# A change to a kernel

A Trainium2 kernel in raw Bass. Each change is traced through the code before it is run; then its result is given, and at the end why.

## The inputs

From the reference program:

~~~python
D_MODEL = 1024
BATCH = 1
SEQ = 512
DEPTH = 1
CHUNK = 64
Q_BLOCK = 128
HEAD_DIM = 64
H_FOX = 8
H_CHK = 8
W_FOX = H_FOX * HEAD_DIM
W_CHK = H_CHK * HEAD_DIM
LEFT_CHUNKS = 8
MAX_REL = 128
N_REL = 2 * MAX_REL + 1
N_BRANCH = 2
D_FF = 4 * D_MODEL
EPS = 1e-6
NEG = -1e30
N_IN = 3 * W_FOX + H_FOX + 3 * W_CHK + N_BRANCH * D_MODEL
SPLITS = tuple(np.cumsum([W_FOX, W_FOX, W_FOX, H_FOX, W_CHK, W_CHK, W_CHK]).tolist())
DEPTH_2 = 2
N_EVEN = (DEPTH_2 + 1) // 2
N_ODD = DEPTH_2 // 2
DN_ALPHA = (2.0 * DEPTH_2) ** 0.25
DN_BETA = (8.0 * DEPTH_2) ** -0.25
LN_EPS = 1e-5
RMS_EPS = 1e-6
GLA_HEADS = 4
GLA_DK = 64
GLA_DV = 128
GLA_GATE_RANK = 16
GLA_TAU = 16.0
GLA_QK = GLA_HEADS * GLA_DK
GLA_V = GLA_HEADS * GLA_DV
GLA_SPLITS = (GLA_QK, GLA_QK, GLA_V, GLA_V, GLA_GATE_RANK)
GLA_IN = sum(GLA_SPLITS)
GLA_OFFSETS = tuple(int(o) for o in np.cumsum(GLA_SPLITS)[:-1])
RW_HEADS = 8
RW_N = 64
RW_W = RW_HEADS * RW_N
RW_DECAY_RANK = 64
RW_A_RANK = 64
RW_GATE_RANK = 160
def setup_inputs(seed=0):
    out = dict(first_inputs(seed))
    for name, value in second_inputs(seed + 1).items():
        if name != "x":
            out[name + "_2"] = value
    return out
def setup_inputs(seed=0):
    import zlib
    import numpy as np
    out = dict(_drawn_inputs(seed))
    spreads = {}
    factors = {'norm1': 7.732,
     'norm2': 3.188,
     'gla_gate_b_2': 7.721,
     'gla_norm_g_2': 8.0,
     'rwkv_w2_2': 2.979,
     'rwkv_a0_2': 8.0,
     'rwkv_k_k_2': 8.0,
     'rwkv_k_a_2': 8.0,
     'rwkv_r_k_2': 3.261,
     'rwkv_ln_g_2': 8.0,
     'rwkv_ln_b_2': 8.0,
     'mla_q_norm_g_2': 8.0,
     'mla_w_q_b_2': 3.131,
     'mla_kv_norm_g_2': 8.0}
    for name, (base, spread) in spreads.items():
        noise = np.random.default_rng([zlib.crc32(name.encode()), seed]).standard_normal(out[name].shape)
        drawn = base * np.exp(spread * noise) if base else spread * noise
        out[name] = __import__('jax').numpy.asarray(drawn.astype(out[name].dtype))
    for name, factor in factors.items():
        out[name] = (out[name] * factor).astype(out[name].dtype)
    return out
~~~

## The kernel

This version passes the check below. Parts that the changes do not touch are left out, as marked.

~~~python
import math
from contextlib import ExitStack
import numpy as np
import concourse.bass as bass
from concourse import mybir
F32 = mybir.dt.float32
F32R = mybir.dt.float32r
BF16 = mybir.dt.bfloat16
I32 = mybir.dt.int32
ACT = mybir.ActivationFunctionType
ALU = mybir.AluOpType
AX = mybir.AxisListType
P = 128
T = 512
D = 1024
KD = D // P
# ... lines 17 to 24 left out
DN_ALPHA = 4.0 ** 0.25
GLA_IN, RW_IN = 1552, 1824
MAX_REL = 128
class Signal:
    def __init__(self, sem):
        self.sem, self.base = sem, 0
    def at(self, n):
        return self.sem, n + self.base
class Chain:
    def __init__(self, eng, signal, before=0):
        self.eng, self.counter, self.before, self.n = eng, signal, before, 0
# ... lines 36 to 39 left out
class Core:
    def __init__(self, nc, ctx):
        self.nc, self.ctx, self.counters, self.stage_no = nc, ctx, {}, 0
    def sb(self, ctx, name, shape, dtype=F32, side="left"):
# ... lines 44 to 48 left out
    def sig(self, name):
        if name not in self.counters:
            self.counters[name] = Signal(self.ctx.enter_context(self.nc.semaphore(name)))
        return self.counters[name]
# ... lines 53 to 56 left out
def spread(ap, count, axis=1):
# ... lines 58 to 63 left out
def constants_stage(core, A):
    nc, ctx = core.nc, core.ctx
    core.x = core.sb(ctx, "x", [P, KD, T])
    core.ident = core.sb(ctx, "ident", [P, P])
    core.ident16 = core.sb(ctx, "ident16", [P, P], BF16)
    core.ones = core.sb(ctx, "ones", [P, P])
    core.mean_ones = core.sb(ctx, "mean_ones", [P, P])
    core.head_ones = core.sb(ctx, "head_ones", [P, P])
    core.head_ident = core.sb(ctx, "head_ident", [P, HD])
    core.causal_mask = core.sb(ctx, "causal_mask", [P, P], BF16)
    core.chunk_mask = core.sb(ctx, "chunk_mask", [P, P], BF16)
    core.tri = core.sb(ctx, "tri", [P, 3, P])
    core.in_chunk = core.sb(ctx, "in_chunk", [P, CPT, HD])
    core.scan_keep = core.sb(ctx, "scan_keep", [P, T])
    core.pick_pair_head = core.sb(ctx, "pick_pair_head", [P, 4, P])
# ... lines 79 to 89 left out
    places, at = [], 0
    for name, src in vectors:
# ... lines 92 to 97 left out
    core.vec = core.sb(ctx, "vec", [P, row_tiles * P])
    core.v = {name: core.vec[:, at:at + n] for name, _, at, n in places}
    with ExitStack() as c:
# ... lines 101 to 173 left out
        def _(e):
            e.wait_ge(*turned.at(1))
            e.activation(core.vec[:, :], bank[0][:, 0:row_tiles * P], ACT.Copy).then_inc(copied.sem, 1)
            for k in range(KD):
                e.wait_ge(*turned.at(k + 2))
                e.activation(core.x[:, k, :], bank[(k + 1) % 2][:, :], ACT.Copy).then_inc(copied.sem, 1)
    core.ended(**COUNT_FROM)
    core.ended(loaded_x=16, loaded_rows=16 * len(places), masks=core.n_masks, rows_zero=1,
               turned=KD + 1, copied=KD + 1)
def activations(core, ctx):
    core.AH = core.sb(ctx, "act_hi", [P, KD, T], F32R)
    core.AL = core.sb(ctx, "act_lo", [P, KD, T], F32R)
class Span:
    def __init__(self, signal, n):
        self.sem, self.before = signal.sem, signal.base
        signal.base += n
    def at(self, n):
        return self.sem, n + self.before
class Part:
    def __init__(self, g, kt, tiles, pieces):
        self.g, self.kt, self.tiles, self.pieces, self.n = g, kt, tiles, pieces, kt * tiles * P
        assert self.n <= KD * P
class Weights:
    LOADS = 3
    def __init__(self, core, ctx):
        self.parts, self.arrivals, self.issued = [], [0] * self.LOADS, 0
        self.raw = [core.sb(ctx, f"w32_{n}", [P, KD * P]) for n in range(self.LOADS)]
        self.landed = [core.sig(f"w_landed{n}") for n in range(self.LOADS)]
        self.hi, self.lo, self.used = core.sig("w_hi_ready"), core.sig("w_lo_ready"), core.sig("w_used")
# ... lines 203 to 208 left out
    def load(self, e, g):
        part, slot = self.parts[g], g % self.LOADS
        if g >= self.LOADS:
            e.wait_ge(*self.lo.at(g - self.LOADS + 1))
        for k0, kt, at, width, src in part.pieces:
            t, col = divmod(at, P)
            first = t * part.kt * P
# ... lines 216 to 222 left out
class Job:
    def __init__(self, weights, name, tiles, kt, pieces, group=1):
        self.name, self.tiles, self.kt, self.group = name, tiles, kt, group
        self.parts = [weights.add(kt, min(group, tiles - u), pieces(u)) for u in range(0, tiles, group)]
    def bind(self, operand, ready, epilogue):
        self.operand, self.ready, self.epilogue = operand, ready, epilogue
# ... lines 229 to 232 left out
HALVES = (slice(0, T // 2), slice(T // 2, T))
EDGE = 4
class Sub:
    def __init__(self, job, u, cols, starts_part, ends_part, group=1):
        self.job, self.u, self.cols, self.starts_part, self.ends_part = job, u, cols, starts_part, ends_part
        self.part, self.t, self.group = job.parts[u // job.group], u % job.group, group
class Gemm:
    SLOTS, BANKS = 5, 6
    def __init__(self, core, ctx, jobs, norms=(), first_parts=SLOTS):
        self.core, self.ctx, self.weights, self.jobs, self.early = core, ctx, core.weights, jobs, first_parts
        self.w_hi = [core.sb(ctx, f"w_hi{r}", [P, KD * P], F32R) for r in range(self.SLOTS)]
        self.w_lo = [core.sb(ctx, f"w_lo{r}", [P, KD * P], F32R) for r in range(self.SLOTS)]
        self.first, self.end = jobs[0].parts[0].g, jobs[-1].parts[-1].g + 1
        self.subs = []
        tiles = [(j, u) for j in jobs for u in range(j.tiles)]
        starts = {j.name: next(n for n, tile in enumerate(tiles) if tile[0] is j) for j in jobs}
        starts["end"] = len(tiles)
        self.edges = {}
        n = 0
        while n < len(tiles):
            behind = next((name for name in norms if starts[name] == n + EDGE), None)
            ahead = next((name for name in norms if starts[name] == n), None)
            if behind or ahead:
                self.edges[behind or ahead, "tail" if behind else "head"] = len(self.subs)
                for h in range(2):
                    for i in range(EDGE):
                        group = 1 if behind else (EDGE, 2)[h] if i == 0 else 0 if i < (EDGE, 2)[h] else 1
                        self.subs.append(Sub(*tiles[n + i], HALVES[h], h == 0, h == 1, group))
                n += EDGE
            else:
                j, u = tiles[n]
                self.subs.append(Sub(j, u, WHOLE, u % j.group == 0, u % j.group == j.group - 1 or u == j.tiles - 1))
                n += 1
        self.bank = [core.ps(ctx, f"acc{r}", [P, T]) for r in range(self.BANKS)]
        partial, made, made_act, acts, dves, found = 0, 0, 0, 0, 0, {}
        for n, s in enumerate(self.subs):
            s.n, s.acc = n, self.bank[n % self.BANKS][:, s.cols]
            found[s.job, s.u, s.cols.start, s.cols.stop] = s
            s.partner = found.get((s.job, s.u - 1, s.cols.start, s.cols.stop))
            if s.ends_part:
                s.part.ended_by = n
            else:
                partial += 1
                s.partial = partial
            epilogue = s.job.epilogue
            made += epilogue.DVE_STEPS[s.u % 2]
            made_act += epilogue.ACT_STEPS
            acts, dves = acts + epilogue.ACT_TAKES[s.u % 2], dves + epilogue.DVE_TAKES[s.u % 2]
            s.made, s.made_act, s.acts, s.dves = made, made_act, acts, dves
        self.partial = Span(core.sig("g_partial"), partial)
        self.act, self.dve = Span(core.sig("g_act"), acts), Span(core.sig("g_dve"), dves)
        self.made, self.made_act = Span(core.sig("g_made_dve"), made), Span(core.sig("g_made_act"), made_act)
# ... lines 285 to 306 left out
    def split_high(self, e, part):
# ... lines 308 to 311 left out
        e.activation(self.w_hi[self.slot(part)][:, 0:part.n], w.raw[part.g % w.LOADS][:, 0:part.n], ACT.Copy)\
         .then_inc(w.hi.sem, 1)
    def split_low(self, e, part):
        w = self.weights
        e.wait_ge(*w.hi.at(part.g + 1))
        e.tensor_tensor(self.w_lo[self.slot(part)][:, 0:part.n], w.raw[part.g % w.LOADS][:, 0:part.n],
                        self.w_hi[self.slot(part)][:, 0:part.n].bitcast(F32), ALU.subtract).then_inc(w.lo.sem, 1)
    def multiply(self, e, group, between):
        w = self.weights
        kt = group[0].job.kt
        for k in range(kt):
            between(group[0].n + len(group) * k / kt, group[0].n + len(group) * (k + 1) / kt)
            for s in group:
                j, slot = s.job, self.slot(s.part)
                if k == 0:
# ... lines 327 to 329 left out
                    if s.starts_part:
                        e.wait_ge(*w.lo.at(s.part.g + 1))
                j.ready(e, s, k)
                hi, lo = (x[:, s.cols] for x in j.operand(s, k))
# ... lines 334 to 336 left out
                last = e.matmul(s.acc, self.w_lo[slot][:, at], hi, start=False, stop=(k == kt - 1))
                if k == kt - 1:
                    last.then_inc(w.used.sem if s.ends_part else self.partial.sem, 1)
    def run(self, *hooks):
# ... lines 341 to 343 left out
        def _(e):
            w.loads_before(e, self.end + w.LOADS)
# ... lines 346 to 386 left out
def always(e, s, k):
# ... lines 388 to 394 left out
class Keep(Epilogue):
    DVE_TAKES = (0, 0)
    def __init__(self, dst, func=None):
        self.dst, self.func = dst, func or ACT.Copy
# ... lines 399 to 407 left out
class KeepShifted(Epilogue):
    DVE_STEPS = (1, 1)
    def __init__(self, dst, share, diff):
        self.dst, self.share, self.diff = dst, share, diff
    def emptied(self, g, s):
        return g.act_of(s)
    def scalar(self, e, g, s):
        e.wait_ge(*g.finished(s))
        e.activation(self.dst(s.u), s.acc, ACT.Copy).then_inc(g.act.sem, 1)
    def vector(self, e, g, s):
        x, diff = self.dst(s.u), self.diff[:, s.n % 2, :]
        e.wait_ge(*g.act_of(s))
        g.dve_through(e, s.n - 2)
        e.tensor_scalar(diff[:, 0:1], x[:, 0:1], -1.0, None, ALU.mult)
        e.tensor_tensor(diff[:, 1:T], x[:, 0:T - 1], x[:, 1:T], ALU.subtract).then_inc(g.made.sem, 1)
        e.wait_ge(*g.made.at(s.made))
        e.scalar_tensor_tensor(out=x, in0=diff, scalar=self.share[:, s.u:s.u + 1], in1=x, op0=ALU.mult, op1=ALU.add)\
# ... lines 425 to 437 stand in the diff
    DVE_STEPS, ACT_STEPS = (1, 1), 1
    def __init__(self, r, y, high, low):
        self.r, self.y, self.high, self.low = r, y, high, low
    def emptied(self, g, s):
        return g.made_act.at(s.made_act)
    def scalar(self, e, g, s):
        r = self.r[:, s.n % 2, s.cols]
# ... lines 445 to 448 left out
        e.activation(self.high(s.u)[:, s.cols], r, ACT.Square).then_inc(g.act.sem, 1)
    def vector(self, e, g, s):
# ... lines 451 to 456 left out
        e.tensor_tensor(self.low(s.u)[:, s.cols], y, self.high(s.u)[:, s.cols].bitcast(F32), ALU.subtract)\
         .then_inc(g.dve.sem, 1)
class SiluTimes(Epilogue):
    DVE_STEPS, DVE_TAKES = (0, 1), (0, 1)
    def __init__(self, gate, y, high, low):
        self.gate, self.y, self.high, self.low = gate, y, high, low
    def emptied(self, g, s):
        return g.made.at(s.made) if s.u % 2 else g.act_of(s)
    def scalar(self, e, g, s):
# ... lines 466 to 470 left out
        else:
            e.wait_ge(*g.made.at(s.made))
            e.activation(self.high(i)[:, s.cols], self.y[:, i % 2, s.cols], ACT.Copy).then_inc(g.act.sem, 1)
    def vector(self, e, g, s):
# ... lines 475 to 483 left out
        e.tensor_tensor(self.low(i)[:, s.cols], y, self.high(i)[:, s.cols].bitcast(F32), ALU.subtract)\
         .then_inc(g.dve.sem, 1)
class GatedSum(Epilogue):
    DVE_STEPS, ACT_TAKES = (0, 2), (0, 1)
    def __init__(self, gates, y, high, low):
        self.gates, self.y, self.high, self.low = gates, y, high, low
    def emptied(self, g, s):
        return g.made.at(s.made - 1) if s.u % 2 else g.dve_of(s)
    def scalar(self, e, g, s):
        if s.u % 2:
            e.wait_ge(*g.made.at(s.made))
            e.activation(self.high(s.u // 2), self.gates[:, s.u // 2, :], ACT.Copy).then_inc(g.act.sem, 1)
    def vector(self, e, g, s):
        i = s.u // 2
        first, second, y = self.gates[:, i, :], self.gates[:, i + KD, :], self.y[:, i % 2, :]
        e.wait_ge(*g.finished(s))
        if s.u % 2 == 0:
            e.tensor_tensor(first, first, s.acc, ALU.mult).then_inc(g.dve.sem, 1)
# ... lines 502 to 506 left out
        e.tensor_tensor(first, first, y, ALU.add).then_inc(g.made.sem, 1)
        e.wait_ge(*g.act_of(s))
        e.tensor_tensor(self.low(i), first, self.high(i).bitcast(F32), ALU.subtract).then_inc(g.dve.sem, 1)
class Lead:
    def __init__(self, core, src, high, low, after=(-1,) * KD):
        self.src, self.high, self.low, self.after = src, high, low, after
        self.hi, self.lo = Span(core.sig("lead_hi"), len(after)), Span(core.sig("lead_lo"), len(after))
    def scalar_after(self, e, n):
        for k, after in enumerate(self.after):
            if after == n:
                e.activation(self.high(k), self.src(k), ACT.Copy).then_inc(self.hi.sem, 1)
    def vector_after(self, e, n):
        for k, after in enumerate(self.after):
            if after == n:
                e.wait_ge(*self.hi.at(k + 1))
                e.tensor_tensor(self.low(k), self.src(k), self.high(k).bitcast(F32), ALU.subtract)\
                 .then_inc(self.lo.sem, 1)
    def tensor(self, e, a, b):
        return
    def gpsimd(self, e):
        return
    def wait(self, e, k):
        e.wait_ge(*self.lo.at(k + 1))
class Square:
# ... lines 531 to 542 stand in the diff
        self.quarter = self.width // 4
        self.squared, self.summed = Span(core.sig("norm_squared"), len(squares)), Span(core.sig("norm_summed"), len(squares))
        self.levelled, self.inverted = Span(core.sig("norm_level"), H), Span(core.sig("norm_var"), H)
        self.early = H == 2 and any(q.cols == WHOLE for q in squares)
# ... lines 547 to 553 stand in the diff
        place = 0
        for i, q in enumerate(squares):
            q.n, width = i, q.cols.stop - q.cols.start
            place = -(-place // width) * width
            q.at = place % self.RING
            place += width
            over = [p for p in squares[:i] if p.at < q.at + width and q.at < p.at + p.cols.stop - p.cols.start]
            q.over = over[-1] if over else None
            q.both = H == 2 and q.cols == WHOLE
        for q in squares:
            together = [p.n for p in squares if (p.both, p.cols) == (q.both, q.cols)]
            q.opens, q.closes = q.n == together[0], q.n == together[-1]
        self.first_of = [min(q.n for q in squares if q.h == h) for h in range(H)]
        self.last_of = [max(q.n for q in squares if q.h == h) for h in range(H)]
# ... lines 568 to 571 left out
    def sums_of(self, h):
        bank, at = (self.core.stat_bank[h], T // 2) if self.H == 2 else (self.core.stat_bank[1], 0)
        return bank[:, at:at + self.quarter]
    def root_of(self, h):
        return self.core.stat_bank[h][:, 0:self.width]
    def early_sums(self):
        return self.core.stat_bank[0][:, T // 2 + P:T // 2 + 2 * P]
    def out(self, h, k):
        if self.in_place:
            return self.src(k)[:, self.spans[h]]
        return self.core.norm_y[:, (h * self.n + k) % 4, 0:self.width]
    def lo_at(self, h, k):
        i = (h * self.n + k) // 2 + 1
        return self.lo_pool.at(i) if k % 2 else self.lo.at(i)
    def take_sum(self, e, q):
# ... lines 587 to 589 left out
        squares = self.squares_of(q)
        for t in range(4):
            rows = slice(32 * t, 32 * t + 32)
            if q.both:
                src = squares.rearrange("p (h t q) -> p h t q", h=2, t=4)[:, :, t, :]
                out = self.early_sums()[rows, :].rearrange("p (h q) -> p h q", h=2)
            else:
                src = squares[:, t * self.quarter:(t + 1) * self.quarter]
# ... lines 598 to 600 left out
    def spread_root(self, e, h):
# ... lines 602 to 605 left out
        last.then_inc(self.spread.sem, 1)
    def tensor(self, e, a, b):
        for h in range(self.H):
            for q in self.squares:
                if q.h == h and a <= q.before < b:
                    self.take_sum(e, q)
            if a <= self.root_before[h] < b:
                self.spread_root(e, h)
    def wait(self, e, s, k):
        for h, reader in enumerate(self.readers):
            if s.n == reader:
                e.wait_ge(*self.lo_at(h, k))
    def level(self, e, h):
        e.wait_ge(*self.summed.at(self.last_of[h] + 1))
        sums, level, at = self.sums_of(h), self.stat_of(h, 0), h * self.quarter
        if self.early:
            e.tensor_scalar(level, self.early_sums()[:, at:at + self.quarter], self.eps * self.features, None,
                            ALU.add).then_inc(self.added.sem, 1)
            e.wait_ge(*self.added.at(h + 1))
            e.tensor_tensor(level, level, sums, ALU.add).then_inc(self.levelled.sem, 1)
        else:
            e.tensor_scalar(level, sums, 1.0 / self.features, self.eps, ALU.mult, ALU.add).then_inc(self.levelled.sem, 1)
        e.wait_ge(*self.levelled.at(h + 1))
        e.reciprocal(self.stat_of(h, 1), self.stat_of(h, 0)).then_inc(self.inverted.sem, 1)
# ... lines 630 to 648 stand in the diff
        for h in range(self.H):
# ... lines 650 to 662 stand in the diff
        return self.ready(q.k, q.h) if self.ready else None
# ... lines 664 to 670 stand in the diff
                    if q.over:
                        e.wait_ge(*self.summed.at(q.over.n + 1))
                    elif self.free:
                        e.wait_ge(*self.free)
                    e.activation(self.squares_of(q), self.src(q.k)[:, q.cols], ACT.Square).then_inc(self.squared.sem, 1)
            if n == self.level_after[h]:
# ... lines 677 to 706 stand in the diff
        for k in range(1, EDGE):
            e.wait_ge(*self.ready(k, 1))
            if k > 1:
                e.wait_ge(*self.totalled.at(k - 1))
# ... lines 711 to 728 stand in the diff
            e.wait_ge(*self.centred.at((q.h + 1) * self.n))
        super().take_sum(e, q)
    def begin(self, e, h, n):
        if n == self.centre_after[h]:
            e.wait_ge(*self.meant.at(h + 1))
            for k in range(self.n):
                x = self.src(k)[:, HALVES[h]]
# ... lines 736 to 742 stand in the diff
            return core.sb(ctx, name, shape)
        at += math.prod(shape[1:]) * 4
# ... lines 745 to 752 stand in the diff
def operand_of(high, low, at=0):
    return lambda s, k: (high[:, at + k, :], low[:, at + k, :])
def behind(core, gemm, name, before, **kinds):
    tail = gemm.edges[name, "tail"]
    head = gemm.edges.get((name, "head"), len(gemm.subs))
    a, b = tail + EDGE - 1, tail + 2 * EDGE - 1
    found = dict(ready=lambda k, h: before.epilogue.there(gemm, gemm.sub_of(before, k, h)), readers=(head, head + EDGE))
    if name != "end":
        found |= dict(high=tile_of(core.AH), low=tile_of(core.AL))
    return tail, head, a, b, found | kinds
def rms_between(core, g, name, before, g_vec, in_place):
# ... lines 764 to 779 stand in the diff
PAIRS = OCT // 2
S_SLOTS, P_SLOTS = 3, 4
WINDOW = 2 * P
def wide_operands(core, ctx):
    return [core.sb(ctx, s, [P, 2, QUAD, T]) for s in ("q_now", "k_now")]
def attention_stage(core, iterations, q, k, v, out, scale, mask=None, near=None, rope=None, placed=None):
    nc = core.nc
    all_links = PAIRS
    wide = rope or placed
    with ExitStack() as c:
        if wide:
            qs, ks = placed or wide_operands(core, c)
# ... lines 792 to 834 left out
        def _(e):
# ... lines 836 to 854 left out
            def scores(it, n):
# ... lines 856 to 866 left out
                if near is None:
# ... lines 868 to 954 left out
        def _(e):
            def stage_q(it, quad):
                e.wait_ge(*scored.at(it * UNITS + (16 * quad - 16)))
                if wide:
                    for j in range(2):
                        last = e.activation(qs[0:HD, quad, j:QUAD:2, :], q(it * 2 + quad)[HD * j:HD * j + HD], ACT.Copy,
                                            scale=scale)
# ... lines 962 to 981 left out
            def copy_v(it, r):
                e.wait_ge(*v_turned.at(it * PAIRS + (r + 1)))
                e.activation(v_tok[:, r // 2, r % 2, :, :], flip[:, :, :], ACT.Copy).then_inc(v_ready.sem, 1)
# ... lines 985 to 1007 left out
def forget_stage(core, fa, forget_bias, qs, ks):
    nc, H = core.nc, 8
    with ExitStack() as c:
# ... lines 1011 to 1018 left out
        spread, kept, own, act_own = core.sig("f_spread"), core.sig("f_kept"), core.sig("f_chain"), core.sig("f_act_chain")
# ... lines 1020 to 1048 left out
        def _(e):
            e.wait_ge(*mag_ready.at(1))
            Chain(e, act_own).link(e.activation(mag[:, :], mag[:, :], ACT.Exp, scale=-1.0))
            e.activation(soft[:, :], mag[:, :], ACT.Ln, bias=1.0).then_inc(soft_ready.sem, 1)
            for h in range(H):
                e.wait_ge(*spread.at(h + 1))
                e.activation(ks[HD:wide, h // QUAD, h % QUAD, :], bank[h % 2][HD:wide, :], ACT.Copy).then_inc(kept.sem, 1)
        @block.tensor
        def _(e):
            e.wait_ge(*picked.at(3))
            e.wait_ge(*cum_ready.at(1))
            for h in range(H):
                if h >= 2:
                    e.wait_ge(*kept.at(h - 1))
                e.matmul(bank[h % 2][0:wide, :], pick[:, h, :], cum[:, :], start=True, stop=True).then_inc(spread.sem, 1)
    core.ended(f_loaded=16, f_picked=4, f_soft_ready=1, f_abs_ready=1, f_cum_ready=1, f_spread=H, f_kept=H,
               f_chain=core.n_chain, f_act_chain=1)
EXTENDED = MAX_REL * 2 + 1 + P - 1
def relative_stage(core, rel_bias, scratch, mask, near, qs, ks):
    nc, H, last = core.nc, 8, 2 * MAX_REL
# ... lines 1069 to 1101 left out
    core.ended(rel_loaded=16, rel_extended=1, rel_stored=16, rel_windows=32, rel_differences=1)
class Results:
    def __init__(self, signal, names):
        self.counter, self.names = signal, list(names)
        self.index = {name: n + 1 for n, name in enumerate(self.names)}
        assert len(self.index) == len(self.names)
        self.marked = 0
# ... lines 1109 to 1112 left out
    def at(self, name, it=0, ahead=0):
        return self.counter.at(it * len(self.names) + (ahead * len(self.names) + self.index[name]))
# ... lines 1115 to 1117 left out
def gla_stage(core, A, gla, glr, o):
    nc = core.nc
    H, pairs = range(GLA_HEADS), range(2)
# ... lines 1121 to 1133 left out
    with ExitStack() as c:
# ... lines 1135 to 1162 left out
        def _(e):
# ... lines 1164 to 1215 left out
            e.wait_ge(*act.at("root"))
# ... lines 1217 to 1319 left out
    core.ended(gla_loaded=16, gla_dve=len(dve_names), gla_act=len(act_names), gla_pe=len(pe_names),
               gla_pool=len(pool_names))
RW_DECAY, RW_GN_EPS = 0.6065306597126334, 64e-5
def rwkv_prepare_stage(core, A, rw, decay, rate, gate):
# ... lines 1324 to 1328 left out
    with ExitStack() as c:
# ... lines 1330 to 1332 left out
        low = core.sb(c, "low_rank", [P, 3, T])
# ... lines 1334 to 1380 left out
    core.ended(rwp_loaded=64, rwp_zeroed=4, rwp_dve=len(dve_names), rwp_act=len(act_names), rwp_pe=len(pe_names))
def rwkv_chunks_stage(core, rw, decay, rate, o, o_at, G, F):
    nc = core.nc
    J, PAIRS4 = range(2), 4
# ... lines 1385 to 1405 left out
    with ExitStack() as c:
# ... lines 1407 to 1470 left out
        def _(e):
# ... lines 1472 to 1499 left out
            def pair(it, more):
# ... lines 1501 to 1529 left out
                for n, power in enumerate((2, 4, 8)):
                    for j in J:
# ... lines 1532 to 1538 left out
                        x_ready = dve.at(f"X{power // 2}{j}" , it)
# ... lines 1540 to 1690 left out
        def _(e):
# ... lines 1692 to 1702 left out
            def root(it, ahead):
# ... lines 1704 to 1749 left out
    core.ended(rw_made_v=PAIRS4)
def rwkv_states_stage(core, y, q, bonus, gate, G, S, g, b):
    nc = core.nc
    J, PAIRS4, HALVES = range(2), 4, range(2)
# ... lines 1754 to 1759 left out
    with ExitStack() as c:
        squares = core.sb(c, "rws_squares", [P, PAIRS4, T])
# ... lines 1762 to 1764 left out
        stat_bank = core.ps(c, "rws_stat_bank", [P, T])
# ... lines 1766 to 1771 left out
        def _(e):
# ... lines 1773 to 1799 left out
            e.wait_ge(*act.at("root"))
# ... lines 1801 to 1803 left out
        def _(e):
# ... lines 1805 to 1820 left out
            for p in pairs:
                e.wait_ge(*pe.at(f"root{p}"))
# ... lines 1823 to 1837 left out
    core.ended(rws_dve=len(dve_names), rws_pe=len(pe_names), rws_act=PAIRS4 + 1)
def output_stage(core, src, out):
    nc = core.nc
    with ExitStack() as c:
# ... lines 1842 to 1857 left out
        def _(e):
            for n, (t, h) in enumerate(halves):
# ... lines 1860 to 1862 left out
                e.activation(rows[:, t % 2, h * T:(h + 1) * T], bank[n % 4][:, :], ACT.Copy).then_inc(copied.sem, 1)
# ... lines 1864 to 1871 left out
    core.ended(out_turned=2 * NT, out_copied=2 * NT, out_stored=16 * NT)
# ... lines 1873 to 1876 left out
def rope_stage(core, A, qr, k_pe):
# ... lines 1878 to 1881 left out
    with ExitStack() as c:
# ... lines 1883 to 1904 left out
        def _(e):
            e.wait_ge(*built.at(3))
            for n, x in enumerate(tiles):
# ... lines 1908 to 1914 left out
        def _(e):
# ... lines 1916 to 1933 left out
            for n, x in enumerate(tiles):
# ... lines 1935 to 1938 left out
    core.ended(rope_loaded=32, rope_built=3, rope_swapped=5, rope_table=2, rope_dve=len(dve_names))
def one_tile(x, at=0):
    return lambda n: x[:, bass.ds(n + at, 1), :].rearrange("p o t -> p (o t)")
def two_tiles(x, at=0):
    return lambda n: x[:, bass.ds(n * 2 + at, 2), :]
def attention(core, qkv, o, o_at, **kinds):
    attention_stage(core, 1, two_tiles(qkv), two_tiles(qkv, 4), two_tiles(qkv, 8), one_tile(o, o_at), HD ** -0.5, **kinds)
def plan(core, A):
# ... lines 1947 to 1949 left out
    def add(name, tiles, kt, pieces, group=1):
# ... lines 1951 to 1959 left out
    for c in range(4):
        add(f"up{c}", KD, KD, columns(A["w_up"][0], c * KD * P, KD))
        add(f"down{c}", KD, KD, columns(A["w_down"][0][c * KD * P:(c + 1) * KD * P], 0, KD))
# ... lines 1963 to 1971 left out
    def heads(view, kt, first, width, group=1):
        each = P // width
        return lambda u: [(0, kt, t * P + i * width, width, view[:, :, (u + t) * each + i, first:first + width])
                          for t in range(group) for i in range(each)]
    for layer, mixed in enumerate(("even_w_out_2", "mla_w_out_2")):
        add(f"mix{layer}", KD, KD, columns(A[mixed][0], 0, KD))
        up, down = A["ffn_w_gate_up_2"][layer], A["ffn_w_down_2"][layer]
        for c, (first, n) in enumerate(CHUNKS):
            add(f"up{layer}{c}", 2 * n, KD,
                lambda u, first=first, up=up: columns(up, u % 2 * FFN2 + (first + u // 2) * P, KD)(0))
            add(f"down{layer}{c}", KD, n, columns(down[first * P:(first + n) * P], 0, n))
        if layer == 0:
            add("kv", 2, KD, columns(odd, MLA_Q, KD))
            add("k_pe", 1, KD, lambda u: [(0, KD, i * ROPE, ROPE, odd_k[:, :, MLA_Q + MLA_KV:]) for i in range(4)])
            add("q", 6, KD, columns(odd, 0, KD))
            add("kn", KD, 2, heads(kv_b, 2, 0, HD, 4), group=4)
            add("v", KD, 2, heads(kv_b, 2, HD, HD, 4), group=4)
            add("qn", KD, 6, heads(q_b, 6, 0, HD))
            add("qr", 4, 6, heads(q_b, 6, HD, ROPE))
# ... lines 1991 to 1997 stand in the diff
    squares = [Square(k, HALVES[h], h, -1, h) for h in range(2) for k in range(KD)]
    norm = Norm(core, tile_of(core.x), KD, squares, tile_of(core.AH), tile_of(core.AL), in_place=False,
                g=core.v["norm1"], eps=1e-6, root=(0, 2), readers=(0, EDGE))
    g.run(norm)
# ... lines 2002 to 2008 stand in the diff
    lead = Lead(core, tile_of(o), tile_of(hid_hi), tile_of(hid_lo), [2 * k - 1 for k in range(KD)])
    def branch_ready(e, s, k):
        if s.u < 2:
            lead.wait(e, 4 * s.u + k)
    def hidden_ready(up):
        def ready(e, s, k):
            if s.n == g.start_of(s.job):
                e.wait_ge(*g.dve_of(g.last_sub(up, k)))
        return ready
# ... lines 2018 to 2020 left out
    J["gates"].bind(act, always, Keep(tile_of(wide), ACT.Sigmoid))
    J["branch"].bind(lambda s, k: (hid_hi[:, 4 * (s.u % 2) + k, :], hid_lo[:, 4 * (s.u % 2) + k, :]), branch_ready,
                     GatedSum(wide, y, tile_of(core.AH), tile_of(core.AL)))
    J["mix"].bind(act, mixed_ready, Residual(core))
    for c in range(4):
        J[f"up{c}"].bind(act, lambda e, s, k: norm2.wait(e, s, k), ReluSquared(r, y, tile_of(hid_hi), tile_of(hid_lo)))
        J[f"down{c}"].bind(operand_of(hid_hi, hid_lo), hidden_ready(J[f"up{c}"]), Residual(core))
    J["gla"].bind(act, lambda e, s, k: final.wait(e, s, k), Keep(tile_of(wide)))
    J["glr"].bind(act, always, Keep(tile_of(wide, 12)))
    names = ["gates", "branch", "mix"] + [f"{s}{c}" for c in range(4) for s in ("up", "down")] + ["gla", "glr"]
# ... lines 2031 to 2035 left out
def rwkv_products(core, ctx, rw):
    J = core.jobs
    diff = core.sb(ctx, "shift_diff", [P, 2, T])
    lead = Lead(core, tile_of(core.x), tile_of(core.AH), tile_of(core.AL))
    act = operand_of(core.AH, core.AL)
    def ready(e, s, k):
        if s.n == 0:
            lead.wait(e, k)
    J["rw"].bind(act, ready, KeepShifted(tile_of(rw), core.v["mu"], diff))
    J["rw_tail"].bind(act, always, KeepShifted(tile_of(rw, 14), core.v["mu_tail"], diff))
    Gemm(core, ctx, [J["rw"], J["rw_tail"]], first_parts=1).run(lead)
    core.stage_no += 1
class SwigluFfn:
    def __init__(self, core, ctx, layer, o, hid_hi, hid_lo):
        J = core.jobs
        self.core, self.layer = core, layer
        r, y = (core.sb(ctx, f"tmp_{s}", [P, 2, T]) for s in "ry")
        act = operand_of(core.AH, core.AL)
        self.lead = Lead(core, tile_of(o), tile_of(core.AH), tile_of(core.AL))
        self.names = [f"mix{layer}"]
        J[f"mix{layer}"].bind(act, self.mix_ready, Residual(core, DN_ALPHA))
        for c in range(len(CHUNKS)):
            up, down = f"up{layer}{c}", f"down{layer}{c}"
# ... lines 2059 to 2065 stand in the diff
    def hidden_ready(self, up):
        def ready(e, s, k):
            if s.n == self.g.start_of(s.job):
                e.wait_ge(*self.g.dve_of(self.g.last_sub(up, 2 * k + 1)))
        return ready
    def norms(self, g, behind_ffn):
        J, layer = self.core.jobs, self.layer
        self.g = g
        self.first_norm = ln_between(self.core, g, f"up{layer}0", J[f"mix{layer}"], layer, 0)
        self.second_norm = ln_between(self.core, g, behind_ffn, J[self.names[-1]], layer, 1)
def even_out_to_mla(core, ctx, o, kn_v, hid_at, qn, qn_at, qr, k_pe):
    J = core.jobs
    norm_space(core, ctx)
    hid_hi, hid_lo = (core.alias(f"hid_{s}", [P, KD, T], F32R, hid_at + n * KD * T * 4) for n, s in enumerate(("hi", "lo")))
    kv_hi, kv_lo = (core.alias(f"kv_{s}", [P, 2, T], F32R, qn_at + n * 2 * T * 4) for n, s in enumerate(("hi", "lo")))
    ffn = SwigluFfn(core, ctx, 0, o, hid_hi, hid_lo)
    act = operand_of(core.AH, core.AL)
    def normed(e, s, k):
        ffn.second_norm.wait(e, s, k)
    for name, at, dst in (("kv", 6, o), ("k_pe", 0, k_pe), ("q", 0, o)):
        J[name].bind(act, normed, Keep(tile_of(dst, at)))
    for name, at in (("kn", 0), ("v", KD)):
        J[name].bind(operand_of(kv_hi, kv_lo), lambda e, s, k: kv_norm.wait(e, s, k), Keep(tile_of(kn_v, at)))
    for name, dst in (("qn", qn), ("qr", qr)):
        J[name].bind(act, lambda e, s, k: q_norm.wait(e, s, k), Keep(tile_of(dst)))
    names = ffn.names + ["kv", "k_pe", "q", "kn", "v", "qn", "qr"]
    g = Gemm(core, ctx, [J[name] for name in names], norms=("up00", "kv"), first_parts=1)
    ffn.norms(g, "kv")
# ... lines 2094 to 2100 stand in the diff
                  tile_of(core.AH), tile_of(core.AL), g=core.v["q_g"], eps=1e-6, features=MLA_Q, spans=(WHOLE,),
                  level=(kn - 1,), root=(kn + 3,), scale=(kn + 2,), readers=(g.start_of(J["qn"]),), lane=1,
                  free=kv_norm.summed.at(2), free_bank=kv_norm.inverted.at(1), ready=lambda k, h: J["q"].epilogue.there(g, g.sub_of(J["q"], k, 1)))
    g.run(ffn.lead, ffn.first_norm, ffn.second_norm, kv_norm, q_norm)
    core.stage_no += 1
def odd_out(core, ctx, o):
    norm_space(core, ctx)
    hid_hi, hid_lo = (core.sb(ctx, f"hid_{s}", [P, KD, T], F32R) for s in ("hi", "lo"))
    ffn = SwigluFfn(core, ctx, 1, o, hid_hi, hid_lo)
    g = Gemm(core, ctx, [core.jobs[name] for name in ffn.names], norms=("up10", "end"), first_parts=1)
    ffn.norms(g, "end")
    g.run(ffn.lead, ffn.first_norm, ffn.second_norm)
    core.stage_no += 1
def first_block(core, A, scratch):
    with ExitStack() as c:
        o, o_at = core.sb(c, "o", [P, 2 * 4, T]), core.nc.sbuf_base - 2 * 4 * T * 4
        activations(core, c)
        with ExitStack() as a:
            qkv_chk = core.sb(a, "qkv_chk", [P, 12, T])
            with ExitStack() as f:
# ... lines 2121 to 2125 left out
                attention(core, qkv, o, 0, mask=core.causal_mask, placed=(qs, ks))
            with ExitStack() as f:
# ... lines 2128 to 2130 left out
                attention(core, qkv_chk, o, 4, near=near, placed=(qs, ks))
        core.wide = core.sb(core.free_wide, "wide", [P, 2 * KD, T], side="right")
        with ExitStack() as p:
            mix_and_ffn(core, p, o, o_at, core.wide)
# ... lines 2135 to 2171 left out
        core = Core(nc, ctx)
        scratch = nc.dram_tensor("rel_scratch", (8, EXTENDED), F32, kind="Internal").ap()
        core.weights, core.jobs, core.free_wide = Weights(core, ctx), {}, ExitStack()
# ... lines 2175 to 2195 left out
~~~

## The check

Each version is built for the chip and then run in the instruction-level simulator with its race detector on. The run must end, and the outputs must be finite and agree with the reference within bounds. A version can fail by a data race, a semaphore race, a deadlock, NaN or inf, wrong values, a read of memory that it has not written, or a refusal by the build. The simulator fills memory that was never written with NaN and refuses most reads of bytes that still belong to an earlier tile. The race detector takes semaphore waits and drains, with what follows from them, as order. Queue order serves between TensorE's matmuls and transposes, except in the row-tile case below; on another engine it does not order a compute instruction's write after an earlier compute instruction's read, whatever the distance. It also counts as data races, when nothing orders them, two engines on one PSUM bank and 32-partition quadrant, reads included; two matmuls from different row tiles of one tiling mode into one bank and quadrant; and two Pool instructions in which different Q7 cores both read or both write the same 16 partitions, the cores being counted from each operand's start partition. A wait on an engine's compute instruction covers its earlier compute instructions. Most reads of SBUF or PSUM bytes last written under another tensor's name are refused, padding included.

## Change 1, to the kernel above

~~~diff
--- before.py
+++ after.py
@@ -425,13 +425,14 @@
          .then_inc(g.dve.sem, 1)
 class Residual(Epilogue):
     ACT_TAKES = (0, 0)
-    def __init__(self, core, alpha=1.0):
-        self.x, self.alpha = core.x, alpha
+    def __init__(self, core, alpha=1.0, x_ready=always):
+        self.x, self.alpha, self.x_ready = core.x, alpha, x_ready
     def scalar(self, e, g, s):
         return
     def vector(self, e, g, s):
         x = self.x[:, s.u, s.cols]
         e.wait_ge(*g.finished(s))
+        self.x_ready(e, s, 0)
         e.scalar_tensor_tensor(out=x, in0=x, scalar=self.alpha, in1=s.acc, op0=ALU.mult, op1=ALU.add)\
          .then_inc(g.dve.sem, 1)
 class ReluSquared(Epilogue):
@@ -531,12 +532,13 @@
     def __init__(self, k, cols, h, after, before):
         self.k, self.cols, self.h, self.after, self.before = k, cols, h, after, before
 class Norm:
-    RING = T * 2
+    RING, LATE_SQUARES = T * 4, False
     def __init__(self, core, src, n, squares, high=None, low=None, in_place=True, g=None, b=None, eps=0.0, features=D,
                  spans=HALVES, level=(-1, -1), root=(0, 0), scale=(-1, -1), ready=None, readers=(), lane=0, free=None, free_bank=None):
         self.core, self.src, self.n, self.high, self.low, self.in_place = core, src, n, high, low, in_place
         self.g, self.b, self.eps, self.features, self.spans, self.ready = g, b, eps, features, spans, ready
-        self.squares, self.level_after, self.root_before, self.scale_after = squares, level, root, scale
+        self.squares, self.level_after, self.root_before = squares, level, root
+        self.scale_after = [[(after, 0, n)] if isinstance(after, int) else after for after in scale]
         self.readers, self.lane, self.free, self.free_bank = readers, lane, free, free_bank
         self.H = H = len(spans)
         self.width = spans[0].stop - spans[0].start
@@ -547,7 +549,6 @@
         self.added = Span(core.sig("norm_added"), H * self.early)
         self.rooted, self.spread = Span(core.sig("norm_rooted"), H), Span(core.sig("norm_spread"), H)
         self.scaled = Span(core.sig("norm_scaled"), H * n)
-        self.placed = Span(core.sig("norm_placed"), (b is not None) * H * n)
         split, odd = high is not None, n // 2
         self.hi, self.lo = Span(core.sig("norm_hi"), split * H * n), Span(core.sig("norm_lo"), split * H * (n - odd))
         self.lo_pool = Span(core.sig("norm_lo_pool"), split * H * odd)
@@ -630,19 +631,12 @@
     def scale(self, e, h, k):
         n = h * self.n + k
         x, root = self.src(k)[:, self.spans[h]], self.root_of(h)
-        if self.b is not None:
-            ins = e.tensor_tensor(x, x, root, ALU.mult)
-        else:
-            if not self.in_place and n >= 4:
-                e.wait_ge(*self.lo_at(*divmod(n - 4, self.n)))
-            ins = e.scalar_tensor_tensor(out=self.out(h, k), in0=x, scalar=self.g[:, k:k + 1], in1=root, op0=ALU.mult,
-                                         op1=ALU.mult)
-        ins.then_inc(self.scaled.sem, 1)
+        if not self.in_place and n >= 4:
+            e.wait_ge(*self.lo_at(*divmod(n - 4, self.n)))
+        e.scalar_tensor_tensor(out=self.out(h, k), in0=x, scalar=self.g[:, k:k + 1], in1=root, op0=ALU.mult,
+                               op1=ALU.mult).then_inc(self.scaled.sem, 1)
     def part_low(self, e, h, k, lo):
-        n = h * self.n + k + 1
-        e.wait_ge(*self.hi.at(n))
-        if self.b is not None:
-            e.wait_ge(*self.placed.at(n))
+        e.wait_ge(*self.hi.at(h * self.n + k + 1))
         e.tensor_tensor(self.low(k)[:, self.spans[h]], self.out(h, k), self.high(k)[:, self.spans[h]].bitcast(F32),
                         ALU.subtract).then_inc(lo.sem, 1)
     def vector_after(self, e, n):
@@ -650,13 +644,14 @@
             self.begin(e, h, n)
             if n == self.level_after[h]:
                 self.level(e, h)
-            if n == self.scale_after[h]:
-                e.wait_ge(*self.spread.at(h + 1))
-                for k in range(self.n + 2):
-                    if k < self.n:
-                        self.scale(e, h, k)
-                    if k >= 2 and k % 2 == 0 and self.high is not None:
-                        self.part_low(e, h, k - 2, self.lo)
+            for after, first, end in self.scale_after[h]:
+                if n == after:
+                    e.wait_ge(*self.spread.at(h + 1))
+                    for k in range(first, end + 2):
+                        if k < end:
+                            self.scale(e, h, k)
+                        if k >= first + 2 and k % 2 == 0 and self.high is not None:
+                            self.part_low(e, h, k - 2, self.lo)
     def begin(self, e, h, n):
         return
     def square_ready(self, q):
@@ -664,7 +659,7 @@
     def scalar_after(self, e, n):
         for h in range(self.H):
             for q in self.squares:
-                if q.h == h and q.after == n:
+                if q.after == n and (q.h == h if self.LATE_SQUARES else h == 0):
                     ready = self.square_ready(q)
                     if ready:
                         e.wait_ge(*ready)
@@ -677,30 +672,25 @@
                 e.wait_ge(*self.inverted.at(h + 1))
                 e.activation(self.stat_of(h, 2), self.stat_of(h, 1), ACT.Sqrt, scale=self.features if self.early else 1.0)\
                  .then_inc(self.rooted.sem, 1)
-            if n == self.scale_after[h]:
-                for k in range(self.n):
-                    self.part_high(e, h, k)
+            for after, first, end in self.scale_after[h]:
+                if n == after:
+                    for k in range(first, end):
+                        self.part_high(e, h, k)
     def part_high(self, e, h, k):
         e.wait_ge(*self.scaled.at(h * self.n + k + 1))
-        if self.b is None:
-            e.activation(self.high(k)[:, self.spans[h]], self.out(h, k), ACT.Copy).then_inc(self.hi.sem, 1)
-            return
-        x = self.src(k)[:, self.spans[h]]
-        affine = dict(scale=self.g[:, k:k + 1], bias=self.b[:, k:k + 1])
-        if self.high is not None:
-            e.activation(self.high(k)[:, self.spans[h]], x, ACT.Identity, **affine).then_inc(self.hi.sem, 1)
-        e.activation(x, x, ACT.Identity, **affine).then_inc(self.placed.sem, 1)
+        e.activation(self.high(k)[:, self.spans[h]], self.out(h, k), ACT.Copy).then_inc(self.hi.sem, 1)
     def gpsimd(self, e):
         for h in range(self.H):
             for k in range(1, self.n if self.high is not None else 0, 2):
                 self.part_low(e, h, k, self.lo_pool)
 class LayerNorm(Norm):
+    LATE_SQUARES = True
     def __init__(self, core, mean=(0, 0), centre=(-1, -1), **kinds):
         n = KD
         super().__init__(core, lambda k: core.x[:, k, :], n, **kinds)
         self.mean_before, self.centre_after = mean, centre
-        self.totals = [EDGE - 1 + EDGE, EDGE - 1 + 2 * EDGE]
-        self.totalled = Span(core.sig("norm_total"), self.totals[1])
+        self.totals = [EDGE - 1 + EDGE - 1, EDGE - 1 + 2 * (EDGE - 1)]
+        self.totalled, self.placed = Span(core.sig("norm_total"), self.totals[1]), Span(core.sig("norm_placed"), 2 * n)
         self.meant, self.centred = Span(core.sig("norm_mean"), 2), Span(core.sig("norm_centred"), 2 * n)
     def gpsimd(self, e):
         total = self.core.norm_total
@@ -711,18 +701,45 @@
             e.tensor_tensor(total[:, :], self.src(0) if k == 1 else total[:, :], self.src(k), ALU.add)\
              .then_inc(self.totalled.sem, 1)
         for h, span in enumerate(HALVES):
-            for i in range(EDGE):
+            for i in range(EDGE - 1):
                 e.wait_ge(*self.ready(EDGE + i, h))
-                e.wait_ge(*self.totalled.at(EDGE - 1 + h * EDGE + i))
+                e.wait_ge(*self.totalled.at(EDGE - 1 + h * (EDGE - 1) + i))
                 e.tensor_tensor(total[:, span], total[:, span], self.src(EDGE + i)[:, span], ALU.add)\
                  .then_inc(self.totalled.sem, 1)
-        super().gpsimd(e)
+        if self.high is not None:
+            for h in range(2):
+                for n, k in enumerate((1, 3, 5, 7, 0, 2, 4, 6)):
+                    x = self.src(k)[:, HALVES[h]]
+                    e.wait_ge(*(self.hi if k % 2 else self.lo).at(h * self.n + k + 1 if k % 2 else h * EDGE + k // 2 + 1))
+                    e.tensor_scalar(x, x, self.b[:, k:k + 1], None, ALU.add).then_inc(self.placed.sem, 1)
+                    if k % 2:
+                        e.wait_ge(*self.placed.at(h * self.n + n + 1))
+                        self.part_low(e, h, k, self.lo_pool)
+    def part_high(self, e, h, k):
+        x = self.src(k)[:, HALVES[h]]
+        e.wait_ge(*self.scaled.at(h * self.n + k + 1))
+        if self.high is None:
+            e.activation(x, x, ACT.Identity, bias=self.b[:, k:k + 1]).then_inc(self.placed.sem, 1)
+        else:
+            e.activation(self.high(k)[:, HALVES[h]], x, ACT.Identity, bias=self.b[:, k:k + 1]).then_inc(self.hi.sem, 1)
+    def part_low(self, e, h, k, lo):
+        if lo is self.lo_pool:
+            return super().part_low(e, h, k, lo)
+        e.wait_ge(*self.hi.at(h * self.n + k + 1))
+        e.scalar_tensor_tensor(out=self.low(k)[:, HALVES[h]], in0=self.src(k)[:, HALVES[h]], scalar=self.b[:, k:k + 1],
+                               in1=self.high(k)[:, HALVES[h]].bitcast(F32), op0=ALU.add, op1=ALU.subtract)\
+         .then_inc(lo.sem, 1)
+    def wait_placed(self, e):
+        e.wait_ge(*self.placed.at(2 * self.n))
     def tensor(self, e, a, b):
         for h, span in enumerate(HALVES):
             if a <= self.mean_before[h] < b:
+                out = self.core.stat_bank[h][:, 0:T // 2]
                 e.wait_ge(*self.totalled.at(self.totals[h]))
-                e.matmul(self.core.stat_bank[h][:, 0:T // 2], self.core.mean_ones[:, :], self.core.norm_total[:, span],
-                         start=True, stop=True).then_inc(self.meant.sem, 1)
+                e.matmul(out, self.core.mean_ones[:, :], self.core.norm_total[:, span], start=True, stop=False)
+                e.wait_ge(*self.ready(self.n - 1, h))
+                e.matmul(out, self.core.mean_ones[:, :], self.src(self.n - 1)[:, span], start=False, stop=True)\
+                 .then_inc(self.meant.sem, 1)
         super().tensor(e, a, b)
     def take_sum(self, e, q):
         if q.k == 0:
@@ -736,7 +753,7 @@
                 e.tensor_tensor(x, x, self.core.stat_bank[h][:, 0:T // 2], ALU.subtract).then_inc(self.centred.sem, 1)
     def square_ready(self, q):
         return self.centred.at(q.h * self.n + q.k + 1)
-def norm_space(core, ctx, at=None):
+def norm_space(core, ctx, layer_norms=True, at=None):
     def buffer(name, shape):
         nonlocal at
         if at is None:
@@ -745,8 +762,10 @@
         return core.alias(name, shape, F32, at - math.prod(shape[1:]) * 4)
     core.norm_squares = buffer("norm_squares", [P, Norm.RING])
     core.norm_stat = buffer("norm_stat", [P, 2, 3, P])
-    core.norm_total = buffer("norm_total", [P, T])
-    core.norm_y = buffer("norm_y", [P, 4, T // 2])
+    if layer_norms:
+        core.norm_total = buffer("norm_total", [P, T])
+    else:
+        core.norm_y = buffer("norm_y", [P, 4, T // 2])
     core.stat_bank = [core.ps(ctx, f"norm_bank{n}", [P, T]) for n in range(2)]
 def tile_of(x, at=0):
     return lambda k: x[:, at + k, :]
@@ -764,16 +783,16 @@
     tail, head, a, b, kinds = behind(core, g, name, before, g=g_vec, in_place=in_place, eps=1e-6)
     squares = [Square(k, WHOLE, 0, tail - EDGE + k, tail - EDGE + k + 1.5) for k in range(EDGE)]
     for h, first in enumerate((tail, tail + EDGE)):
-        squares += [Square(EDGE + i, HALVES[h], h, first + i, first + i + 1.5) for i in range(EDGE)]
-    return Norm(core, lambda k: core.x[:, k, :], KD, squares, level=(a, b), root=(a + 2.75, head + 2.5),
-                scale=(b - 1, b), **kinds)
+        squares += [Square(EDGE + i, HALVES[h], h, first + i, first + i + (1.5 if first + i < b else 2.5)) for i in range(EDGE)]
+    return Norm(core, lambda k: core.x[:, k, :], KD, squares, level=(a, b), root=(a + 2.75, head + 3.5),
+                scale=([(b - 1, 0, 4), (b, 4, KD)], b), **kinds)
 def ln_between(core, g, name, before, layer, half):
     tail, head, a, b, kinds = behind(core, g, name, before, g=core.v[f"ln_g{layer}{half}"],
                                      b=core.v[f"ln_b{layer}{half}"], eps=1e-5)
-    squares = [Square(k, HALVES[0], 0, a, a + 3.25) for k in range(KD)]
-    squares += [Square(k, HALVES[1], 1, b, head + 3) for k in range(KD)]
+    squares = [Square(k, HALVES[0], 0, a, a + 2.75) for k in range(KD)]
+    squares += [Square(k, HALVES[1], 1, b, head + 2.75) for k in range(KD)]
     return LayerNorm(core, squares=squares, mean=(a + 1.5, head + 0.5), centre=(a, b), level=(a + 1, b),
-                     root=(a + 4.5, head + 4), scale=(b, b), **kinds)
+                     root=(a + 4.25, head + 4), scale=([(b - 1, 0, 4), (b, 4, KD)], b), **kinds)
 QUAD = 4
 OCT = 2 * QUAD
 UNITS = OCT * NT
@@ -1991,7 +2010,7 @@
 CHUNKS = [(0, 6), (6, 8), (14, 8)]
 def first_products(core, ctx, fa, qkv, qkv_chk):
     jobs = [core.jobs[name] for name in ("fa", "fox", "chk")]
-    norm_space(core, ctx)
+    norm_space(core, ctx, False)
     for job, dst in zip(jobs, (fa, qkv, qkv_chk)):
         job.bind(operand_of(core.AH, core.AL), lambda e, s, k: norm.wait(e, s, k), Keep(tile_of(dst)))
     g = Gemm(core, ctx, jobs, norms=("fa",))
@@ -2002,7 +2021,7 @@
     core.stage_no += 1
 def mix_and_ffn(core, ctx, o, o_at, wide):
     J = core.jobs
-    norm_space(core, ctx, o_at)
+    norm_space(core, ctx, False, o_at)
     hid_hi, hid_lo = (core.sb(ctx, f"hid_{s}", [P, KD, T], F32R) for s in ("hi", "lo"))
     r, y = (core.sb(ctx, f"tmp_{s}", [P, 2, T]) for s in "ry")
     act = operand_of(core.AH, core.AL)
@@ -2059,7 +2078,10 @@
             self.names += [up, down]
             J[up].bind(act, lambda e, s, k: self.first_norm.wait(e, s, k),
                        SiluTimes(r, y, tile_of(hid_hi), tile_of(hid_lo)))
-            J[down].bind(operand_of(hid_hi, hid_lo), self.hidden_ready(J[up]), Residual(core, 1.0 if c else DN_ALPHA))
+            J[down].bind(operand_of(hid_hi, hid_lo), self.hidden_ready(J[up]), Residual(core, 1.0 if c else DN_ALPHA, always if c else self.x_ready))
+    def x_ready(self, e, s, k):
+        if s.u == 0:
+            self.first_norm.wait_placed(e)
     def mix_ready(self, e, s, k):
         if s.u == 0:
             self.lead.wait(e, k)
@@ -2094,7 +2116,7 @@
     head, kn = g.edges["kv", "head"], g.start_of(J["kn"])
     kv_norm = Norm(core, tile_of(o, 6), 2, [Square(k, WHOLE, 0, head + 4 + k, head + 7) for k in range(2)],
                    tile_of(kv_hi), tile_of(kv_lo), g=core.v["kv_g"], eps=1e-6, features=MLA_KV, spans=(WHOLE,),
-                   level=(head + 6,), root=(head + 8.5,), scale=(head + 7,), readers=(kn,),
+                   level=(head + 6,), root=(head + 9.5,), scale=(head + 7,), readers=(kn,),
                    ready=lambda k, h: J["kv"].epilogue.there(g, g.sub_of(J["kv"], k, 1)))
     there = [g.last_sub(J["q"], k).n for k in range(6)]
     q_norm = Norm(core, tile_of(o), 6, [Square(k, WHOLE, 0, there[k], there[k] + 1.5) for k in range(6)],
~~~

### Trace

1. Hunks in order.
 - `Residual` gains `x_ready`, called by DVE after `finished`.
 - `Norm`: `RING` grows from 2T to 4T floats, adds `LATE_SQUARES`, and `scale_after` becomes lists of (after, first, end).
 - `placed` moves to `LayerNorm`. Base `scale`, `part_low` and `part_high` lose the bias branch.
 - Non-LayerNorm squares are all issued in the h=0 pass.
 - `LayerNorm`: seven tiles are totalled on Pool and the eighth goes through a second PE matmul. The bias is added to x by Pool, or by ACT when `high is None`.
 - `norm_space` allocates either `norm_total` or `norm_y`.
 - Positions change in `rms_between`, `ln_between` and `kv_norm`. Down chunk 0 gets `x_ready`.

2. Space. The LayerNorm layout was 4096+3072+2048+4096 = 13312 bytes; it is now 8192+3072+2048 = 13312. The other layout is 8192+3072+4096 = 15360. In `mix_and_ffn` it aliases `o`, of 8*512*4 = 16384 bytes, so it fits. `first_products` grows by 2048. Its visible tensors (weights 12288+40960, x, o, AH/AL, two qkv tensors, norm) come to about 185 KB with about 10 KB of constants, against 208 KiB. Some allocations are left out, but the total is not near the limit.

3. Which buffer does each norm need? `norm_y` is used only when `in_place` is false. LayerNorm, `kv_norm` and `q_norm` keep the default True, and `first_products` and `mix_and_ffn` pass False for the layer-norm flag. Each has its buffer.

4. Totals. Pool increments `totalled` three times (k=1..3), then three per half. `totals` = [6, 9]. Waits before the half adds are at(3), 4, 5, then 6, 7, 8, which match. The eighth tile enters by `e.wait_ge(*self.ready(self.n - 1, h))` and a matmul with `start=False`. Both matmuls write `stat_bank[h][:, 0:256]`, and PE issues nothing else to that bank between them. The first clears the bank's bits per the Trainium skill's PSUM page, but no other group is open there: the h sums start later, behind `centred`. The second adds.

5. Could that PE wait hang? For h=0 it sits at a+1.5, in sub a+1. `ready(7,0)` is the Residual of sub a, incremented before `vector_after(a)`, where DVE waits on `meant`. For h=1 it sits at head+0.5, and sub b's Residual likewise precedes. DVE writes x[7] in centring only after `meant`, so the PE read is ordered.

6. LayerNorm squares: 256 wide in a ring of 2048, so h0 fills eight slots and h1 reuses each after `summed.at(over.n + 1)`. H0 sums at a+2.75 wait for 8 centred. DVE supplied them at `vector_after(a)`, then `level` at a+1 waits for those sums. PE needs nothing later from DVE in sub a+2. The root at a+4.25 is inside sub b, and DVE waits for it at b-1. Sub b is an h=1 tail sub with `starts_part` false, and its bank is that of b-6, already emptied. No cycle.

7. Scale pieces. (b-1,0,4): k runs 0..5, scaling 0..3, with lows 0 and 2 at k=2 and 4. (b,4,8): k runs 4..9, lows 4 and 6. ACT makes highs 0..3 at b-1 and 4..7 at b, in `scaled` order. DVE then centres h1, waiting for `meant` at head+0.5. With the first head group of four, that is k=1; PE has needed only lo(0,0), which DVE made earlier. H1 sums at head+2.75 are k=5; needed h0 lows come from DVE before centring and from Pool. The h1 root at head+4 precedes the first h1 operand wait. `LATE_SQUARES` keeps the h0 highs ahead of h1 squares on ACT.

8. Is AH overwritten at b-1 while mix still reads it? Highs for h0 write columns 0..255, and sub b reads columns 256..511. Every h0 sub precedes the spread matmul, which DVE waits for before `scaled`; TensorE completes matmuls in order per the TensorE page. Disjoint columns and that wait close this.

9. Bias on Pool. Order is 1,3,5,7,0,2,4,6. For odd k Pool waits hi.at(h*8+k+1), adds b, increments `placed`, waits placed.at(h*8+n+1), then makes the low. For k=1 that is 1; for k=7 in h1 it is 12. For even k it waits lo.at(h*4+k//2+1), the last being 8. The DVE low has read x unbiased and computed (x+b)-high, so the add follows both readers. `lo_at` for h1, k=7 is lo_pool.at(8), the eighth odd. The GPSIMD page's warning on consecutive Pool instructions is met by the `placed` wait, and partitions match anyway.

10. Pool earlier read x for the totals and now writes it. Is that WAR ordered? totalled, meant, centred, the squares chain, scaled, hi leads back to Pool. It closes by waits.

11. Next x user: down chunk 0. `Residual` at u=0 waits placed.at(16), and Pool's sixteen depend on nothing of down chunk 0 or later. Later DVE residuals follow that wait. Mix uses no `x_ready`, being before the norm. With `high is None`, ACT waits `scaled` and increments `placed` sixteen times, long after the Pool ones. Other stages start after this block.

12. RMS norms between jobs. Four 512-wide squares fill the ring, then eight 256-wide ones wrap over squares 0 and 1, then 2 and 3, each waiting on `summed`. PE positions are tail-2.5 ... tail+0.5, tail+1.5 ... 4.5, then 5.5, 6.5, 7.5, 9.5: monotone, in q.n order. Root h1 at head+3.5 is k=7, after the sums at head+1.5 (k=3). DVE at b scales h0 4..7, then levels. The `norm_y` ring wait needs lows of n-4, made at b-1 and by Pool. ACT at b squares tile 7 first, whose Residual is done. No cycle.

13. First products: ACT now issues all sixteen squares before the h0 sqrt. H1 squares wait on h0 sums, which PE performs at 0 before waiting for the root. Then sqrt h0 follows. H1 sums at 1 and root at 2 follow. This closes.

14. `kv_norm` root moves to head+9.5, inside sub head+9 (q tile 2), while DVE waits for it after head+7. PE must have q tile 2's low weights by then. There are five slots: kv0, kv1, k_pe, q0, q1; q2 reuses kv0's, freed at head+4. DVE can split it before head+7, but the splitting schedule is in lines left out. The accumulator of head+9 needs head+3's, emptied by ACT earlier. Nothing printed shows a hang.

15. Operands: ACT Identity with a bias pointer, Pool `tensor_scalar` on SBUF only, DVE `scalar_tensor_tensor` with at most one PSUM tensor. All are legal, and g*root*x+b is the old formula.

16. Forecast: no fault is found. The riskiest new access is Pool's in-place bias on x, closed by the `hi`/`lo` waits and `wait_placed`; the residual doubt is the unseen split schedule at head+9.5. The version should pass.

Verdict before the run: it passes the check (chance of passing: 82 in 100).

### Result

The version deadlocked.

~~~text
DeadlockException: Deadlock detected!
simulate(): machine quiescent with 23 timeline(s) still parked — deadlock:
  core 0 I-11644: parked on SemWait { wait: SyncWait { sync_type: semaphore, id: 104, ant_name: Some("w_lo_ready"), wait_mode: sem_ge_imm, wait_value: Some(235), wait_reg: None }, receive_overhead_ns: 0 }
  core 0 I-11869: parked on SemWait { wait: SyncWait { sync_type: semaphore, id: 139, ant_name: Some("norm_hi"), wait_mode: sem_ge_imm, wait_value: Some(82), wait_reg: None }, receive_overhead_ns: 35 }
  core 0 I-14591: parked on SemWait { wait: SyncWait { sync_type: semaphore, id: 131, ant_name: Some("norm_squared"), wait_mode: sem_ge_imm, wait_value: Some(75), wait_reg: None }, receive_overhead_ns: 12 }
  core 0 I-15666: parked on SemWait { wait: SyncWait { sync_type: semaphore, id: 138, ant_name: Some("norm_scaled"), wait_mode: sem_ge_imm, wait_value: Some(81), wait_reg: None }, receive_overhead_ns: 8 }
  core 0 I-16355: parked on SemWait { wait: SyncWait { sync_type: semaphore, id: 137, ant_name: Some("norm_spread"), wait_mode: sem_ge_imm, wait_value: Some(11), wait_reg: None }, receive_overhead_ns: 7 }
[cut]
~~~

## Trying a fix

The counts 16+12+12+16+16 end `second_norm` at `norm_squared` 72, `norm_scaled` and `norm_hi` 80, `norm_spread` 10. So TensorE awaits `q_norm`'s first square (75); DVE (11), ACT (81) and Pool (82) await `kv_norm`. `w_lo_ready` 235 is a load's; the list is cut. With `there[0]` = head+7, TensorE sums that square at head+8.5. ACT issues it after head+7, behind `kv_norm`'s `part_high`; that needs DVE's scale, which needs the spread root. The change's `root=(head + 9.5,)` puts that behind the sum: a cycle. This repair spreads first. At head+8.5 hook order puts `kv_norm` ahead of `q_norm`; delaying `scale` also breaks the cycle but moves two engines. The other printed roots show no such inversion.

~~~diff
--- before.py
+++ after.py
@@ -2117,5 +2117,5 @@
     kv_norm = Norm(core, tile_of(o, 6), 2, [Square(k, WHOLE, 0, head + 4 + k, head + 7) for k in range(2)],
                    tile_of(kv_hi), tile_of(kv_lo), g=core.v["kv_g"], eps=1e-6, features=MLA_KV, spans=(WHOLE,),
-                   level=(head + 6,), root=(head + 9.5,), scale=(head + 7,), readers=(kn,),
+                   level=(head + 6,), root=(head + 8.5,), scale=(head + 7,), readers=(kn,),
                    ready=lambda k, h: J["kv"].epilogue.there(g, g.sub_of(J["kv"], k, 1)))
     there = [g.last_sub(J["q"], k).n for k in range(6)]
~~~

TensorE now spreads the `kv_norm` root before it waits for square 75. The root needs only the sums at head+7, the level after head+6 and ACT's square root, all earlier. DVE then scales, ACT makes the highs and issues the square. No count or space total changes. The remaining risk is a fault the stop hid, chiefly in `odd_out`, where `high is None` runs for the first time; its printed waits close. Chance of passing: 88 in 100.

The patched version passed the check.

The pass confirms the cycle through the root position and shows that `odd_out` hid no second fault; the patched version was not run on a chip. The patch cures the fault without adding a wait. It gives up one part of the change, the later `kv_norm` root, and puts that line back as it was. Moving `scale` to head+8 while keeping head+9.5 is another possible repair; no run tested it.

## Why change 1 failed

A wait can be met only if what raises its semaphore is not queued, on some in-order engine, behind work that needs the waiting engine to go on. This comes from the code's waits and the order of its hooks. The loop in `run` that calls the hooks and the first lines of `take_sum`, where TensorE waits for the square, are left out; the parked wait for `norm_squared` 75 and the pass of the patched version bear out the reading.

Before the change both the `kv_norm` root and the first `q_norm` sum stood at head+8.5, and the order of the `run` call put the root first. A chip would hang too (not run): the Trainium skill's page on debugging hangs lists an unsatisfiable set of semaphore waits as a cause.

The trace in hindsight. Step 14 went wrong: "Nothing printed shows a hang." It tested the move to head+9.5 only against weight slots and accumulator banks, and looked at no other hook's wait on the way there.

The `q_norm` definition shows one: `Square(k, WHOLE, 0, there[k], there[k] + 1.5)`. The call `g.run(ffn.lead, ffn.first_norm, ffn.second_norm, kv_norm, q_norm)` also decides which norm ACT serves first after head+7. Step 16 then found no fault and named the unseen split schedule as the residual doubt, although the positions that decide the order, and the `run` call, were printed. The patched version leaves that schedule alone and passes.

To carry over. When a norm's PE position is moved later than another norm's sum, list every hook's waits between the two positions on PE, ACT and DVE, in the order given to `run`, and look for work that PE awaits before the new position but that is queued behind a step which needs the moved operation. Here that work is a square behind the moved norm's scale step.
